# A change to a kernel

A Trainium2 kernel in Tile. Each change is traced through the code before it is run; then its result is given, and at the end why.

## The inputs

From the reference program:

~~~python
D_MODEL = 1024
BATCH = 1
SEQ = 256
DEPTH = 1
GRID_W = 64
CTX_LEN = 256
N_MIXERS = 2
M_HEADS = 4
M_DV = D_MODEL // M_HEADS
M_DK = M_DV // 2
M_CHUNK = 128
M_PROJ = 2 * M_HEADS * M_DK + 2 * M_HEADS * M_DV + 4 * M_HEADS
F_GROUPS = 8
F_GROUP_DIM = D_MODEL // F_GROUPS
FFN_DIM = 2816
CONV_W = 3
EPS = 1e-6
PLE_DIM = 256
MIX_WIDTH = D_MODEL
GDN_WIDTH = D_MODEL // 2
GDN_HEAD_DIM = 128
GDN_HEADS = GDN_WIDTH // GDN_HEAD_DIM
FOX_WIDTH = MIX_WIDTH - GDN_WIDTH
FOX_HEAD_DIM = 64
FOX_HEADS = FOX_WIDTH // FOX_HEAD_DIM
CONV_WIDTH = 4
CHUNK = 64
Q_BLOCK = 128
D_FF = -(-8 * D_MODEL // (3 * 256)) * 256
IN_SIZES = [3 * GDN_WIDTH, GDN_WIDTH, GDN_HEADS, GDN_HEADS, 3 * FOX_WIDTH, FOX_HEADS]
D_IN = sum(IN_SIZES)
IN_SPLITS = [sum(IN_SIZES[:i + 1]) for i in range(len(IN_SIZES) - 1)]
_drawn_inputs = setup_inputs
def setup_inputs(seed=0):
    out = dict(first_inputs(seed))
    for name, value in second_inputs(seed + 1).items():
        if name != "x":
            out[name + "_2"] = value
    return out
def setup_inputs(seed=0):
    import zlib
    import numpy as np
    out = dict(_drawn_inputs(seed))
    spreads = {}
    factors = {'ffn_conv_b': 6.832, 'ple_norm_w_2': 4.374}
    for name, (base, spread) in spreads.items():
        noise = np.random.default_rng([zlib.crc32(name.encode()), seed]).standard_normal(out[name].shape)
        drawn = base * np.exp(spread * noise) if base else spread * noise
        out[name] = __import__('jax').numpy.asarray(drawn.astype(out[name].dtype))
    for name, factor in factors.items():
        out[name] = (out[name] * factor).astype(out[name].dtype)
    return out
~~~

## The kernel

This version passes the check below. Parts that the changes do not touch are left out, as marked.

~~~python
from contextlib import ExitStack
import concourse.bass as bass
import concourse.tile as tile
from concourse import mybir
from concourse._compat import with_exitstack
F32 = mybir.dt.float32
F32R = mybir.dt.float32r
BF16 = mybir.dt.bfloat16
AF = mybir.ActivationFunctionType
ALU = mybir.AluOpType
AX = mybir.AxisListType
P = 128
D = 1024
EPS = 1e-6
NFF = 22
ROWS = {}
_o = 0
for _n, _w in (("post_mix", 1024), ("post_ffn", 1024), ("pre_ffn", 1024), ("ada_b", 6144), ("m_norm", 1024),
               ("m_b", 3088), ("attn_norm", 1024), ("ffn_norm", 1024), ("ple_norm", 1024), ("final", 1024),
               ("gdn_norm", 128), ("a_log", 4), ("dt", 4), ("fox_b", 8)):
    ROWS[_n] = (_o, _w)
    _o += _w
COLS = {}
# ... lines 24 to 27 left out
NCOLS = _o
CONSTS = {}
# ... lines 30 to 33 left out
NCONST = _o
HOME = {f"ada{_s}": "AD" for _s in (2, 3, 4, 5)}
for _n, _tags in (("M", "big16 kT qT mST mYC mNr s512 mN"), ("X", "ctx8 hmod hTch hTcl"), ("Y", "mCX mE msT mti mr selM kw"),
                  ("F", "fa ah al"),
                  ("W", "lev cv knT KQ AQ vb w512 gE gC gT gU gQ gu gS gr1 goi kdec og2 zg fq fk fv fP fPT selX cfr crow cpad"),
                  ("Q", "pTh pTl p_t pp")):
    for _t in _tags.split():
        HOME[_t] = _n
@with_exitstack
def tile_blocks(ctx: ExitStack, tc: tile.TileContext, A, out, dump=lambda *a: None):
    nc = tc.nc
    V, S, T, G = nc.vector, nc.scalar, nc.tensor, nc.gpsimd
    def pool(name, bufs=1, **kw):
        return ctx.enter_context(tc.tile_pool(name=name, bufs=bufs, **kw))
    cp = pool("cp")
    wp = pool("wp")
    sb = pool("sb")
    psA = pool("psA", bufs=4, space=bass.MemoryType.PSUM)
    psB = pool("psB", bufs=4, space=bass.MemoryType.PSUM)
    cnt, ph = [0], ["p0"]
    def nm(s):
        cnt[0] += 1
        return f"{ph[0]}_{s}_{cnt[0]}"
    scopes = {}
    def open_scope(name):
        cm = tc.tile_pool(name=name, bufs=1, reuse_waits="tile")
        scopes[name] = (cm, cm.__enter__())
    def close_scope(name):
        scopes.pop(name)[0].__exit__(None, None, None)
    def st(shape, tag, bufs=1, dt=F32):
        p = scopes[HOME[tag]][1] if tag in HOME else sb
        return p.tile(shape, dt, tag=tag, bufs=bufs, name=nm(tag))
    def pA():
        return psA.tile([P, 512], F32, tag="A", name=nm("A"))
    def pB():
        return psB.tile([P, 512], F32, tag="B", name=nm("B"))
    def mm(o, l, r, start, stop):
        T.matmul(o, l, r, start=start, stop=stop, skip_group_check=True)
    def row(name, lo=0, n=None):
        a, w = ROWS[name]
        return A["rows"][a + lo:a + lo + (w if n is None else n)].partition_broadcast(P)
    x_t = st([P, 2, D], "tok8", 3)
    open_scope("AD")
    open_scope("M")
    open_scope("X")
    ctx_t = st([P, 2, D], "ctx8")
    nc.sync.dma_start(out=x_t, in_=A["x"].rearrange("(t p) d -> p t d", p=P))
    cols = cp.tile([P, NCOLS], F32, name="cols")
    nc.sync.dma_start(out=cols, in_=A["cols"])
    kc = cp.tile([P, NCONST], F32, name="kc")
    nc.sync.dma_start(out=kc, in_=A["consts"])
    nc.sync.dma_start(out=ctx_t, in_=A["ctx"].rearrange("(t p) d -> p t d", p=P))
    def cst(name):
        a, w = CONSTS[name]
        return kc[:, a:a + w]
    def col(name, i=None):
        a, w = COLS[name]
        return cols[:, a:a + w] if i is None else cols[:, a + i:a + i + 1]
    ident = cst("ident")
    ones = cp.tile([P, 512], F32, name="ones")
    G.memset(ones, 1.0)
    mhalf = cp.tile([P, 16], F32, name="mhalf")
    G.memset(mhalf, -0.5)
    idb = cp.tile([P, P], BF16, name="idb")
    V.tensor_copy(idb, ident)
    mU3 = cp.tile([P, 3, P], BF16, name="mU3")
    mL3 = cp.tile([P, 3, P], BF16, name="mL3")
    mU4 = cp.tile([P, 4, P], BF16, name="mU4")
    for m3, src in ((mU3, "mU"), (mL3, "mL")):
        G.memset(m3[:, 1, :], 0.0)
        V.tensor_copy(m3[:, 0, :], cst(src))
        V.tensor_copy(m3[:, 2, :], cst(src))
    V.tensor_copy(mU4, cst("mU").unsqueeze(1).to_broadcast([P, 4, P]))
    def wload(src, n=1024):
        r = wp.tile([P, 1024], F32, tag="wr", bufs=4, name=nm("wr"))
        h = wp.tile([P, 1024], F32R, tag="wh", bufs=3, name=nm("wh"))
        l = wp.tile([P, 1024], F32R, tag="wl", bufs=3, name=nm("wl"))
        nc.sync.dma_start(out=r[:, :n], in_=src)
        S.copy(h[:, :n], r[:, :n])
        V.tensor_tensor(out=l[:, :n], in0=r[:, :n], in1=h[:, :n].bitcast(F32), op=ALU.subtract)
        return h, l
    def split(h, l, src):
        S.copy(h, src)
        V.tensor_tensor(out=l, in0=src, in1=h.bitcast(F32), op=ALU.subtract)
    def mm3(o, ah, al, bh, bl, start, stop):
        mm(o, ah, bh, start, False)
        mm(o, ah, bl, False, False)
        mm(o, al, bh, False, stop)
    def formA(accs, toks, h, l, j):
        for kk in range(2):
            k = 2 * j + kk
            w = slice(kk * 512, (kk + 1) * 512)
            for acc, (xh, xl, t) in zip(accs, toks):
                tk = slice(t * P, (t + 1) * P)
                mm3(acc, xh[:, k, tk], xl[:, k, tk], h[:, w], l[:, w], k == 0, k == 7)
    def formB(accs, hh, hl, h, l, j, opens):
        for kk in range(2):
            k = 2 * j + kk
            for f, o in enumerate(accs):
                w = slice(kk * 512 + f * P, kk * 512 + (f + 1) * P)
                mm(o, h[:, w], hh[:, k, :], k == 0 and opens[f], False)
                mm(o, h[:, w], hl[:, k, :], False, False)
                mm(o, l[:, w], hh[:, k, :], False, k == 7)
    def rstd_of(ss, n, scale, name="rs"):
        v = st([P, n], name + "_var", 3)
        V.tensor_scalar(out=v, in0=ss, scalar1=scale, scalar2=EPS, op0=ALU.mult, op1=ALU.add)
        r = st([P, n], name + "_rstd", 3)
        G.tensor_tensor(out=r, in0=v, in1=mhalf[:, :n], op=ALU.pow)
        return r
    def sumsq(src, acc):
        j = st([P, 1024], "junk", 1, BF16)
        S.activation(j[:, :src.free_size()], src, AF.Square, accum_out=acc)
    def newT():
        return (st([P, 8, 256], "hTh", 1, F32R), st([P, 8, 256], "hTl", 1, F32R))
    def transT(hh, hl, src, t):
        for half in range(2):
            pb = pB()
            for i in range(4):
                k = half * 4 + i
                T.transpose(pb[:, i * P:(i + 1) * P], src[:, k * P:(k + 1) * P], ident)
            o = slice(half * 4, half * 4 + 4)
            split(hh[:, o, t * P:(t + 1) * P], hl[:, o, t * P:(t + 1) * P], pb.rearrange("p (k t) -> p k t", k=4))
    def norm_T(xsrc, wbc, shbc=None):
        hh, hl = newT()
        for t in range(2):
            ss = st([P, 1], "nss", 4)
            sumsq(xsrc[:, t, :], ss)
            r = rstd_of(ss, 1, 1.0 / D, "n")
            xn = st([P, D], "xn", 2)
            V.scalar_tensor_tensor(out=xn, in0=xsrc[:, t, :], scalar=r, in1=wbc, op0=ALU.mult, op1=ALU.mult)
            if shbc is not None:
                G.tensor_tensor(out=xn, in0=xn, in1=shbc, op=ALU.add)
            transT(hh, hl, xn, t)
        return hh, hl
# ... lines 168 to 184 left out
    V.tensor_scalar(out=ce, in0=ce, scalar1=1.0, scalar2=None, op0=ALU.add)
    V.reciprocal(ce, ce)
    csil = cp.tile([P, 8, 2], F32, name="csil")
    V.tensor_tensor(out=csil.rearrange("p k c -> p (k c)"), in0=ce, in1=col("c"), op=ALU.mult)
    c4 = cp.tile([P, 8, 4], F32R, name="c4")
    split(c4[:, :, 0:2], c4[:, :, 2:4], csil)
    ph[0] = "xnT"
    xnT = st([P, 8, 512], "big16")
    for t, (src, tt) in enumerate(((ctx_t, 0), (ctx_t, 1), (x_t, 0), (x_t, 1))):
        ss = st([P, 1], "nss", 4)
# ... lines 195 to 197 left out
        V.tensor_scalar(out=xn, in0=src[:, tt, :], scalar1=r, scalar2=None, op0=ALU.mult)
# ... lines 199 to 201 left out
                k = half * 4 + i
                T.transpose(pb[:, i * P:(i + 1) * P], xn[:, k * P:(k + 1) * P], ident)
            V.tensor_copy(xnT[:, half * 4:half * 4 + 4, t * P:(t + 1) * P], pb.rearrange("p (k t) -> p k t", k=4))
    ph[0] = "ada0"
    mod_ps = [pA() for _ in range(4)]
    for k in range(8):
        for s in range(2):
            h, l = wload(A["ada_w"][k * P:(k + 1) * P, s * D:(s + 1) * D])
            for n in range(2):
                o = mod_ps[2 * s + n][0:4, :]
                w = slice(n * 512, (n + 1) * 512)
                mm(o, c4[:, k, :], h[:, w], k == 0, False)
                mm(o, c4[:, k, :], l[:, w], False, k == 7)
    modr = st([4, 2048], "ctx8")
    for i in range(4):
        V.tensor_copy(modr[:, i * 512:(i + 1) * 512], mod_ps[i][0:4, :])
# ... lines 218 to 223 left out
    V.tensor_tensor(out=mod, in0=modc[:, :, 0:2], in1=modc[:, :, 2:4], op=ALU.add)
    V.tensor_tensor(out=mod, in0=mod, in1=col("ada_b").unsqueeze(2).to_broadcast([P, 16, 2]), op=ALU.add)
    gs1 = st([P, 8, 2], "gs1")
    V.scalar_tensor_tensor(out=gs1, in0=mod[:, 8:16, :], scalar=1.0, in1=col("pre_mix").unsqueeze(2).to_broadcast([P, 8, 2]),
                           op0=ALU.add, op1=ALU.mult)
    hh, hl = newT()
    hc, hcl = st([P, 8, 256], "hTch", 1, F32R), st([P, 8, 256], "hTcl", 1, F32R)
# ... lines 231 to 238 left out
    ph[0] = "ada"
    adacc = {}
    def ada_acc(s):
        acc = st([P, D], f"ada{s}")
        for k in range(8):
            r = wp.tile([P, 1024], F32, tag="wr", bufs=4, name=nm("wr"))
            nc.sync.dma_start(out=r, in_=A["ada_w"][k * P:(k + 1) * P, s * D:(s + 1) * D])
            if k == 0:
                V.tensor_scalar(out=acc, in0=r, scalar1=csil[:, 0, 0:1], scalar2=None, op0=ALU.mult)
            else:
                V.scalar_tensor_tensor(out=acc, in0=r, scalar=csil[:, k, 0:1], in1=acc, op0=ALU.mult, op1=ALU.add)
        adacc[s] = acc
# ... lines 251 to 261 left out
            V.scalar_tensor_tensor(out=res[:, sl], in0=pb, scalar=1.0 if kind == "scale" else 0.0, in1=bb[:, sl],
                                   op0=ALU.add, op1=ALU.add)
# ... lines 264 to 266 left out
    ph[0] = "gates"
# ... lines 268 to 273 left out
    def small_proj(gwr, parts):
        ntok = 256 * len(parts)
        pg = pB()
        for i, (hh, hl) in enumerate(parts):
            o = pg[0:32, i * 256:(i + 1) * 256]
            for k in range(8):
                mm(o, gwr[:, k, :], hh[:, k, :], k == 0 and i == 0, False)
                mm(o, gwr[:, k, :], hl[:, k, :], False, k == 7)
        gr = st([32, 512], "xn", 2)
        V.tensor_copy(gr[:, :ntok], pg[0:32, :ntok])
        nt = ntok // P
        pt = pB()
        for t in range(nt):
            T.transpose(pt[:, t * 32:(t + 1) * 32], gr[:, t * P:(t + 1) * P], ident[0:32, 0:32])
        ga = st([P, nt, 32], "ga")
        V.tensor_copy(ga.rearrange("p a b -> p (a b)"), pt[:, :nt * 32])
        g = st([P, nt, 16], "gg")
        V.tensor_tensor(out=g, in0=ga[:, :, 0:16], in1=ga[:, :, 16:32], op=ALU.add)
        return g
    def log_sigmoid(dst, f, shape):
        na = st(shape, "ls_a", 2)
        V.scalar_tensor_tensor(out=na, in0=f, scalar=-1.0, in1=f, op0=ALU.mult, op1=ALU.min)
        S.activation(na, na, AF.Exp)
        S.activation(na, na, AF.Ln, bias=1.0)
        V.scalar_tensor_tensor(out=dst, in0=f, scalar=0.0, in1=na, op0=ALU.min, op1=ALU.subtract)
    gts = small_proj(gwr, [(hc, hcl), (hh, hl)])
    V.tensor_tensor(out=gts, in0=gts, in1=gb16.unsqueeze(1).to_broadcast([P, 4, 16]), op=ALU.add)
    lf = st([P, 4, 2, 4], "lf")
    log_sigmoid(lf, gts.rearrange("p t (a b c) -> p t a b c", a=2, b=2)[:, :, :, 1, :], [P, 4, 2, 4])
# ... lines 303 to 310 left out
    R = st([P, 512], "s512", 6)
# ... lines 312 to 314 left out
    CM = st([P, 512], "s512", 6)
    T1 = st([P, 512], "s512", 6)
    CN = st([P, 384], "mN")
    G.memset(T1, 0.0)
    G.memset(CN, 0.0)
    G.memset(Yt, 0.0)
    f4, b4 = slice(0, 4), slice(64, 68)
    lfF, lfB = slice(32, 36), slice(96, 100)
# ... lines 323 to 327 left out
        V.tensor_tensor(out=Yt[q, :], in0=R[q, :], in1=Bt[q, :], op=ALU.subtract)
# ... lines 329 to 334 left out
        V.tensor_scalar(out=T1[q, 0:256], in0=Yt[q, 0:256], scalar1=ce_, scalar2=None, op0=ALU.subtract)
        V.tensor_scalar(out=T1[q, 256:512], in0=CM[q, 256:512], scalar1=ce_, scalar2=-1.0, op0=ALU.subtract, op1=ALU.mult)
        V.scalar_tensor_tensor(out=T1[m, 256:512], in0=Bt[q, 256:512], scalar=-1.0, in1=CM[q, 256:512], op0=ALU.mult,
                               op1=ALU.subtract)
# ... lines 339 to 342 left out
    ST = st([P, 4, P], "mST")
# ... lines 344 to 346 left out
        T.transpose(pyt[:, t * P:(t + 1) * P], Yt[:, (2 + t) * P:(3 + t) * P], ident)
    YC = st([P, 2, P], "mYC")
    V.tensor_copy(YC.rearrange("p a b -> p (a b)"), pyt[:, 0:256])
    for q, ts3 in ((f4, (0, 1, 1)), (b4, (0, 0, 1))):
        for i, t in enumerate(ts3):
            V.tensor_copy(CN[q, i * P:(i + 1) * P], CM[q, 256 + t * P:256 + (t + 1) * P])
    CNr = st([P, 2, 384], "mNr", 1, F32R)
    split(CNr[:, 0, :], CNr[:, 1, :], CN)
    selc = st([P, 8], "selc")
    V.tensor_scalar(out=selc.rearrange("p (a b) -> p a b", a=2), in0=ident.rearrange("p (a b) -> p a b", a=2)[:, :, 0:4],
                    scalar1=-1.0, scalar2=None, op0=ALU.mult)
    ph[0] = "kvq"
    dk = P ** -0.5
    bk = st([P, 4], "bk")
    V.tensor_scalar(out=bk, in0=col("m_bqk")[:, 4:8], scalar1=dk, scalar2=None, op0=ALU.mult)
    kT = st([P, 4, 512], "kT")
    qT = st([P, 4, 256], "qT")
    acc = [pA() for _ in range(4)]
    for j in range(4):
        h, l = wload(A["m_in"][4 + j])
        formB([a[:, 0:256] for a in acc], hc, hcl, h, l, j, [True] * 4)
        formB([a[:, 256:512] for a in acc], hh, hl, h, l, j, [False] * 4)
    for f in range(4):
        S.activation(kT[:, f, :], acc[f], AF.Identity, bias=bk[:, f:f + 1], scale=dk)
    ada_acc(2)
    vx = st([P, 4, 4, 257], "big16")
    G.memset(vx[:, :, :, 256:257], 1.0)
# ... lines 374 to 376 left out
        acc = [pA() for _ in range(4)]
# ... lines 378 to 380 left out
        for t in range(4):
            V.tensor_tensor(out=vx[:, t, 2 * n:2 * n + 2, 0:256], in0=acc[t].rearrange("p (a b) -> p a b", a=2),
                            in1=bv[:, :512].rearrange("p (a b) -> p a b", a=2), op=ALU.add)
    acc = [pA() for _ in range(2)]
    for j in range(4):
        h, l = wload(A["m_in"][j])
        formB([acc[f // 2][:, (f % 2) * 256:(f % 2) * 256 + 256] for f in range(4)], hh, hl, h, l, j,
              [True, False, True, False])
    for f in range(4):
        S.activation(qT[:, f, :], acc[f // 2][:, (f % 2) * 256:(f % 2) * 256 + 256], AF.Identity, bias=col("m_bqk", f))
    dump("kT", kT.rearrange("p a b -> p (a b)"))
    dump("vx", vx.rearrange("p a b c -> p (a b c)"))
    ph[0] = "state"
    close_scope("X")
# ... lines 395 to 397 left out
    CX = st([P, 2, 4, 257], "mCX")
# ... lines 399 to 411 left out
                mm(pc[:, :257], kw[s, dr][:, h_, :], vx[:, s, h_, :], s == 0, s == 1)
            S.copy(CX[:, dr, h_, :], pc[:, :257])
    ph[0] = "mlo"
    og = st([P, 2, D], "tok8", 3)
    for n in range(2):
        bo = st([P, D], "bct", 2)
        nc.sync.dma_start(out=bo[:, :512], in_=row("m_b", 2048 + n * 512, 512))
        acc = [pA() for _ in range(2)]
        for j in range(4):
            h, l = wload(A["m_in"][16 + 4 * n + j])
            formA(acc, [(hh, hl, 0), (hh, hl, 1)], h, l, j)
        for t in range(2):
            V.tensor_tensor(out=og[:, t, n * 512:(n + 1) * 512], in0=acc[t], in1=bo[:, :512], op=ALU.add)
    hs = st([P, 2, D], "tok8", 3)
    rT = {}
    blk = {0: ((0, 0, 0), (1, 0, 1), (2, 1, 1)), 1: ((0, 0, 0), (1, 1, 0), (2, 1, 1))}
    for h_ in range(4):
        pS = pB()
        for s in range(2):
            mm(pS[:, s * 256:(s + 1) * 256], kT[:, h_, 256 + s * P:256 + (s + 1) * P], qT[:, h_, :], s == 0, True)
        for dr in range(2):
            pE = pB()
            sel = selM[:, 4 * dr + h_, :]
            mm(pE[:, 0:384], idb, (mU3, mL3)[dr].rearrange("p a b -> p (a b)"), True, False)
            mm(pE[:, 0:384], sel, CNr[:, 0, :], False, False)
            mm(pE[:, 0:384], sel, CNr[:, 1, :], False, True)
            E = st([P, 384], "mE", 2)
            cut = 256 if dr == 0 else 128
            ch = 64 * dr + h_
# ... lines 441 to 464 left out
                    V.tensor_scalar(out=ho, in0=r_[:, 0:256], scalar1=dd, scalar2=None, op0=ALU.mult)
                else:
                    V.scalar_tensor_tensor(out=ho, in0=r_[:, 0:256], scalar=dd, in1=ho, op0=ALU.mult, op1=ALU.add)
    ada_acc(4)
    ada_acc(3)
    ada_acc(5)
    ph[0] = "mln"
    mng = st([P, D], "bct", 2)
    nc.sync.dma_start(out=mng, in_=row("m_norm"))
    S.activation(og, og, AF.Sigmoid)
    for t in range(2):
        G.tensor_tensor(out=og[:, t, :], in0=og[:, t, :], in1=mng, op=ALU.mult)
    mh, ml = newT()
    for t in range(2):
        ss = st([P, 4], "mss", 2)
# ... lines 480 to 491 left out
    def proj2(name, hh, hl):
        acc = [[None, None], [None, None]]
        for n in range(2):
            for t in range(2):
                acc[t][n] = pA()
            for j in range(4):
                h, l = wload(A[name][4 * n + j])
                formA([acc[0][n], acc[1][n]], [(hh, hl, 0), (hh, hl, 1)], h, l, j)
        return acc
    ph[0] = "mout"
    x1 = post(proj2("m_out", mh, ml), gg1, x_t)
    dump("x1", x1.rearrange("p a b -> p (a b)"))
    ph[0] = "adafin"
# ... lines 505 to 509 left out
        acc = [[pA(), pA()], [pA(), pA()]]
        def do_up(c):
            pu, pg = pB(), pB()
            regs = [pu[:, 0:256], pu[:, 256:512], pg[:, 0:256], pg[:, 256:512]]
            for j in range(4):
                h, l = wload(A[up][4 * c + j])
                formB(regs, hh, hl, h, l, j, [True, False, True, False])
            a = act(c, pu, pg)
            ah = st([P, 2, 256], "ah", 2, F32R)
            al = st([P, 2, 256], "al", 2, F32R)
            split(ah.rearrange("p a b -> p (a b)"), al.rearrange("p a b -> p (a b)"), a)
            return ah, al
        def do_down(c, ah, al):
            for i in range(2):
                k = 2 * c + i
                h, l = wload(A[down][k])
                for t in range(2):
                    tk = slice(t * P, (t + 1) * P)
                    for n in range(2):
                        sl = slice(n * 512, (n + 1) * 512)
                        mm3(acc[t][n], ah[:, i, tk], al[:, i, tk], h[:, sl], l[:, sl], k == 0, k == NFF - 1)
# ... lines 531 to 553 left out
        V.tensor_tensor(out=a, in0=pu, in1=a, op=ALU.mult)
        return a
    ph[0] = "ffn1"
    hh, hl = norm_T(x1, gs2, sh2)
    x2 = post(ffn("ffn_up", "ffn_down", hh, hl, act1), gg2, x1)
    dump("x2", x2.rearrange("p a b -> p (a b)"))
    ph[0] = "n2"
    def bcrow(name):
        t = st([P, D], "bct", 2)
        nc.sync.dma_start(out=t, in_=row(name))
        return t
# ... lines 565 to 567 left out
    hh, hl = norm_T(x2, bcrow("attn_norm"))
# ... lines 569 to 572 left out
    ph[0] = "small2"
# ... lines 574 to 576 left out
    gnw = st([P, P], "gnw")
    nc.sync.dma_start(out=gnw, in_=row("gdn_norm"))
    ph[0] = "dec"
# ... lines 580 to 582 left out
    V.tensor_tensor(out=Gt, in0=sm[:, :, 0:4], in1=par[:, 4:8].unsqueeze(1).to_broadcast([P, 2, 4]), op=ALU.add)
    V.tensor_scalar(out=Gt, in0=Gt, scalar1=-1.0, scalar2=None, op0=ALU.mult)
    log_sigmoid(Gt, Gt, [P, 2, 4])
    V.tensor_tensor(out=Gt, in0=Gt, in1=ea.unsqueeze(1).to_broadcast([P, 2, 4]), op=ALU.mult)
    beta = st([P, 2, 4], "beta")
    S.activation(beta, sm[:, :, 4:8], AF.Exp, scale=-1.0)
    V.tensor_scalar(out=beta, in0=beta, scalar1=1.0, scalar2=None, op0=ALU.add)
    V.reciprocal(beta, beta)
    lfx = st([P, 2, 8], "lfx")
    V.tensor_tensor(out=lfx, in0=sm[:, :, 8:16], in1=par[:, 8:16].unsqueeze(1).to_broadcast([P, 2, 8]), op=ALU.add)
# ... lines 593 to 601 left out
    cf = st([P, 2, 8], "cf")
# ... lines 603 to 606 left out
    V.tensor_scalar(out=neg1, in0=eg1, scalar1=-1.0, scalar2=None, op0=ALU.mult)
    kd0 = st([P, 4], "kd0")
    V.tensor_tensor(out=kd0, in0=gcs[:, 1, 0:4], in1=gcs[:, 0, 0:4], op=ALU.subtract)
    S.activation(kd0, kd0, AF.Exp)
    ET = []
    for t in range(2):
        gr_ = st([P, 4, P], "w512", 4)
        V.tensor_tensor(out=gr_, in0=triF.unsqueeze(1).to_broadcast([P, 4, P]),
                        in1=Gt[:, t, :].unsqueeze(2).to_broadcast([P, 4, P]), op=ALU.mult)
# ... lines 616 to 618 left out
        e = st([P, 4, P], "gE", 2)
        S.activation(e.rearrange("p a b -> p (a b)"), pe, AF.Exp)
        ET.append(e)
    cpad = st([P, 2, 32], "cpad")
    G.memset(cpad, 0.0)
    V.tensor_copy(cpad[:, :, 0:8], cf)
    pcr = pB()
    for t in range(2):
        T.transpose(pcr[0:32, t * P:(t + 1) * P], cpad[:, t, :], ident)
    crow = st([32, 384], "crow")
    V.tensor_copy(crow[:, 0:128], pcr[0:32, 0:128])
    V.tensor_copy(crow[:, 128:384], pcr[0:32, 0:256])
    cfr = st([32, 2, 384], "cfr", 1, F32R)
    split(cfr[:, 0, :], cfr[:, 1, :], crow)
    selx = st([32, 8], "selx")
    V.tensor_scalar(out=selx, in0=ident[0:32, 0:8], scalar1=-1.0, scalar2=None, op0=ALU.mult)
    selX = st([32, 8, P], "selX", 1, F32R)
    S.copy(selX, selx.unsqueeze(2).to_broadcast([32, 8, P]))
    ph[0] = "conv"
    def inB(base):
        acc = [pA(), pA()]
        regs = [acc[f // 2][:, (f % 2) * 256:(f % 2) * 256 + 256] for f in range(4)]
        for j in range(4):
            h, l = wload(A["w_in"][base * 4 + j])
            formB(regs, hh, hl, h, l, j, [True, False, True, False])
        return regs
    def conv4(base):
        regs = inB(base)
# ... lines 647 to 656 left out
        return dst
    def toks(src, t):
        pb = pB()
        for h_ in range(4):
            T.transpose(pb[:, h_ * P:(h_ + 1) * P], src[:, h_, t * P:(t + 1) * P], ident)
        return pb
    def bc4(ap):
        return ap.unsqueeze(2).to_broadcast([P, 4, P])
    def v4(ap):
        return ap.rearrange("p (a b) -> p a b", a=4)
    def l2(pb, scale):
        ss = st([P, 4], "l2s", 4)
        for h_ in range(4):
            sumsq(pb[:, h_ * P:(h_ + 1) * P], ss[:, h_:h_ + 1])
        r = rstd_of(ss, 4, 1.0, "l")
        if scale != 1.0:
            V.tensor_scalar(out=r, in0=r, scalar1=scale, scalar2=None, op0=ALU.mult)
        o = st([P, 4, P], "w512", 4)
        V.tensor_tensor(out=o, in0=v4(pb), in1=bc4(r), op=ALU.mult)
        return o
    ck = conv4(1)
    knT = [st([P, 4, P], "knT", 2) for t in range(2)]
    KQ = [st([P, 4, 2, P], "KQ", 2) for t in range(2)]
    kdec = None
# ... lines 681 to 683 left out
        G.tensor_tensor(out=kb, in0=kn, in1=bc4(beta[:, t, :]), op=ALU.mult)
# ... lines 685 to 693 left out
    AQ = [st([P, 4, 2, P], "AQ", 2) for t in range(2)]
# ... lines 695 to 702 left out
    cv = conv4(2)
    vb = [st([P, 4, P], "vb", 2) for t in range(2)]
    for t in range(2):
        V.tensor_tensor(out=vb[t], in0=v4(toks(cv, t)), in1=bc4(beta[:, t, :]), op=ALU.mult)
    ph[0] = "inv"
    lev = st([P, 7, P], "lev", 1, BF16)
    nc.gpsimd.dma_start(out=lev, in_=A["lev"])
    U, Tm = [None, None], [None, None]
    def levmask(t, i, dst):
        G.tensor_tensor(out=dst, in0=AQ[t][:, :, 0, :], in1=lev[:, i, :].unsqueeze(1).to_broadcast([P, 4, P]), op=ALU.mult)
# ... lines 713 to 716 left out
        V.tensor_tensor(out=U[t], in0=ident.unsqueeze(1).to_broadcast([P, 4, P]), in1=c1, op=ALU.subtract)
        Tm[t] = st([P, 4, P], "gT", 3)
        S.copy(Tm[t].rearrange("p a b -> p (a b)"), toks(U[t], 0))
    for i in range(1, 7):
        for t in range(2):
# ... lines 722 to 726 left out
            Q = st([P, 4, P], "gQ", 2)
# ... lines 728 to 746 left out
    def mm4(lf_, rf_):
        pb = pB()
        for h_ in range(4):
            mm(pb[:, h_ * P:(h_ + 1) * P], lf_(h_), rf_(h_), h_ == 0, True)
        return pb
    def sc4(tag, bufs=1):
        return st([P, 4, P], tag, bufs)
    def fl(ap):
        return ap.rearrange("p a b -> p (a b)")
    ogzg = st([P, 2, D], "tok8", 3)
    o_g, zg = ogzg[:, :, 0:512], ogzg[:, :, 512:1024]
    ph[0] = "gdn"
    u0 = sc4("gu", 2)
    S.copy(fl(u0), mm4(lambda h: U[0][:, h, :], lambda h: vb[0][:, h, :]))
    S.copy(o_g[:, 0, :], mm4(lambda h: AQ[0][:, h, 1, :], lambda h: u0[:, h, :]))
    S1 = sc4("gT", 3)
    S.copy(fl(S1), mm4(lambda h: kdec[:, h, :], lambda h: u0[:, h, :]))
    pw = mm4(lambda h: KQ[1][:, h, 0, :], lambda h: S1[:, h, :])
    r1 = sc4("gC", 3)
    V.tensor_tensor(out=r1, in0=v4(pw), in1=bc4(neg1), op=ALU.mult)
    V.tensor_tensor(out=r1, in0=r1, in1=vb[1], op=ALU.add)
    u1 = sc4("gu", 2)
    S.copy(fl(u1), mm4(lambda h: U[1][:, h, :], lambda h: r1[:, h, :]))
    pin = mm4(lambda h: KQ[1][:, h, 1, :], lambda h: S1[:, h, :])
    oi = sc4("gC", 3)
    V.tensor_tensor(out=oi, in0=v4(pin), in1=bc4(eg1), op=ALU.mult)
    pout = mm4(lambda h: AQ[1][:, h, 1, :], lambda h: u1[:, h, :])
    V.tensor_tensor(out=o_g[:, 1, :], in0=pout, in1=fl(oi), op=ALU.add)
    dump("o_g", o_g)
    ph[0] = "z"
    acc = [pA(), pA()]
    for j in range(4):
        h, l = wload(A["w_in"][12 + j])
        formA(acc, [(hh, hl, 0), (hh, hl, 1)], h, l, j)
    for t in range(2):
        S.activation(zg[:, t, :], acc[t], AF.Silu)
        G.tensor_tensor(out=v4(zg[:, t, :]), in0=v4(zg[:, t, :]), in1=gnw.unsqueeze(1).to_broadcast([P, 4, P]), op=ALU.mult)
    ph[0] = "foxp"
    fqk = st([P, 2, 4, 256], "tok8", 3)
    fq, fk = fqk[:, 0], fqk[:, 1]
    regs = inB(4)
    for f in range(4):
        S.activation(fq[:, f, :], regs[f], AF.Copy, scale=0.125)
    regs = inB(5)
    for f in range(4):
        S.copy(fk[:, f, :], regs[f])
    fv = st([P, 2, 512], "fv")
    acc = [pA(), pA()]
    for j in range(4):
        h, l = wload(A["w_in"][24 + j])
        formA(acc, [(hh, hl, 0), (hh, hl, 1)], h, l, j)
    for t in range(2):
        S.copy(fv[:, t, :], acc[t])
    ph[0] = "fox"
    oT_h, oT_l = newT()
    for f in range(4):
        po = pA()
        for e in range(2):
            hd = 2 * f + e
            pl_ = slice(64 * e, 64 * e + 64)
            pS = pB()
            mm(pS[:, 0:384], idb, mL3.rearrange("p a b -> p (a b)"), True, False)
            mm(pS[:, 0:384], selX[:, hd, :], cfr[:, 0, :], False, False)
            mm(pS[:, 0:384], selX[:, hd, :], cfr[:, 1, :], False, False)
            mm(pS[:, 0:128], fq[pl_, f, 0:128], fk[pl_, f, 0:128], False, False)
            mm(pS[:, 128:384], fq[pl_, f, 128:256], fk[pl_, f, 0:256], False, True)
            mx = st([P, 2], "fmx", 4)
            V.tensor_reduce(out=mx[:, 0:1], in_=pS[:, 0:128], op=ALU.max, axis=AX.X)
            V.tensor_reduce(out=mx[:, 1:2], in_=pS[:, 128:384], op=ALU.max, axis=AX.X)
            V.tensor_tensor(out=mx, in0=mx, in1=cf[:, :, hd], op=ALU.add)
            nb = st([P, 2], "fnb", 4)
            V.tensor_tensor(out=nb, in0=cf[:, :, hd], in1=mx, op=ALU.subtract)
            Pr = st([P, 384], "fP", 2)
            sm_ = st([P, 2], "fsm", 4)
            S.activation(Pr[:, 0:128], pS[:, 0:128], AF.Exp, bias=nb[:, 0:1], accum_out=sm_[:, 0:1])
            S.activation(Pr[:, 128:384], pS[:, 128:384], AF.Exp, bias=nb[:, 1:2], accum_out=sm_[:, 1:2])
# ... lines 823 to 825 left out
            pt = pB()
            for b in range(3):
                T.transpose(pt[:, b * P:(b + 1) * P], Pr[:, b * P:(b + 1) * P], ident)
            PT = st([P, 384], "fPT", 2)
            V.tensor_copy(PT, pt[:, 0:384])
            vs = slice(64 * hd, 64 * hd + 64)
            mm(po[pl_, 0:256], fv[:, 0, vs], PT[:, 0:256], True, False)
            mm(po[pl_, 128:256], fv[:, 1, vs], PT[:, 256:384], False, True)
        split(oT_h[:, 4 + f, 0:256], oT_l[:, 4 + f, 0:256], po[:, 0:256])
    ph[0] = "gn"
    for t in range(2):
        ss = st([P, 4], "l2s", 4)
        for h_ in range(4):
            sumsq(o_g[:, t, h_ * P:(h_ + 1) * P], ss[:, h_:h_ + 1])
        r = rstd_of(ss, 4, 1.0 / P, "l")
        V.tensor_tensor(out=v4(o_g[:, t, :]), in0=v4(o_g[:, t, :]), in1=bc4(r), op=ALU.mult)
        V.tensor_tensor(out=o_g[:, t, :], in0=o_g[:, t, :], in1=zg[:, t, :], op=ALU.mult)
# ... lines 843 to 846 left out
    ph[0] = "wout"
    acc = proj2("w_out", oT_h, oT_l)
    def resid(acc, xres):
        xnew = st([P, 2, D], "tok8", 3)
        for t in range(2):
            for n in range(2):
                sl = slice(n * 512, (n + 1) * 512)
                V.tensor_tensor(out=xnew[:, t, sl], in0=acc[t][n], in1=xres[:, t, sl], op=ALU.add)
        return xnew
# ... lines 856 to 859 left out
    ph[0] = "ffn2"
    def act2(c, pu, pg):
        a = st([P, 512], "fa", 2)
        S.activation(a, pg, AF.Silu)
        V.tensor_tensor(out=a, in0=pu, in1=a, op=ALU.mult)
        return a
    hh, hl = norm_T(h2, bcrow("ffn_norm"))
    h3 = resid(ffn("gate_up", "w_down", hh, hl, act2), h2)
    dump("h3", h3.rearrange("p a b -> p (a b)"))
    ph[0] = "ple"
# ... lines 870 to 890 left out
    hh, hl = norm_T(h3, bcrow("ple_norm"))
    acc = proj2("ple_gate", hh, hl)
# ... lines 893 to 898 left out
        V.tensor_tensor(out=y, in0=y, in1=pp[:, t, :], op=ALU.mult)
        V.tensor_tensor(out=y, in0=y, in1=h3[:, t, :], op=ALU.add)
# ... lines 901 to 903 left out
        V.scalar_tensor_tensor(out=y, in0=y, scalar=r, in1=fw, op0=ALU.mult, op1=ALU.mult)
# ... lines 905 to 907 left out
    def nchunk(w):
        c = w.shape[1] // 512
        return np.ascontiguousarray(w.reshape(4, 2, 128, c, 512).transpose(3, 0, 2, 1, 4)).reshape(c * 4, 128, 1024)
    def pairs(w):
        return w.reshape(1024, 2, 11, 256).transpose(0, 2, 1, 3).reshape(1024, 5632)
    def cmaj(v, n):
        return v.reshape(n, 128).T
# ... lines 915 to 929 left out
    lev = [((p_ >> (l + 1)) == (f_ >> (l + 1))) & (((p_ >> l) & 1) == 0) & (((f_ >> l) & 1) == 1) for l in range(7)]
    consts = dict(ident=np.eye(128, dtype=f), mU=np.where(f_ >= p_, f(0), big), mL=np.where(f_ <= p_, f(0), big),
                  triF=(p_ <= f_).astype(f), triS=(p_ > f_).astype(f), lev=np.zeros((128, 0), f))
# ... lines 933 to 947 left out
def kernel(**inputs):
# ... lines 949 to 956 left out
    for name, a in laid.items():
        a = _np.ascontiguousarray(a)
        arrays[f"in_{name}_dram"] = a
        args[name] = nc.dram_tensor(f"in_{name}_dram", a.shape, _mybir.dt.from_np(a.dtype), kind="ExternalInput").ap()
    out = nc.dram_tensor("out_0_dram", (256, 1024), _mybir.dt.float32, kind="ExternalOutput").ap()
# ... lines 962 to 966 left out
~~~

## The check

Each version is built for the chip and then run in the instruction-level simulator with its race detector on. The run must end, and the outputs must be finite and agree with the reference within bounds. A version can fail by a data race, a semaphore race, a deadlock, NaN or inf, wrong values, a read of memory that it has not written, or a refusal by the build. The simulator fills memory that was never written with NaN and refuses most reads of bytes that still belong to an earlier tile. Tile gives a tile its slot at its first write; tiles of one tag take their slots in the order in which the code first writes them, while other ready work may be reordered; a deadlock over slots is found when the kernel is built. The race detector takes semaphore waits and drains, with what follows from them, as order. Queue order serves between TensorE's matmuls and transposes, except in the row-tile case below; on another engine it does not order a compute instruction's write after an earlier compute instruction's read, whatever the distance. It also counts as data races, when nothing orders them, two engines on one PSUM bank and 32-partition quadrant, reads included; two matmuls from different row tiles of one tiling mode into one bank and quadrant; and two Pool instructions in which different Q7 cores both read or both write the same 16 partitions, the cores being counted from each operand's start partition. A wait on an engine's compute instruction covers its earlier compute instructions. Most reads of SBUF or PSUM bytes last written under another tensor's name are refused, padding included.

## Change 1, to the kernel above

~~~diff
--- before.py
+++ after.py
@@ -56,7 +56,7 @@
         return f"{ph[0]}_{s}_{cnt[0]}"
     scopes = {}
     def open_scope(name):
-        cm = tc.tile_pool(name=name, bufs=1, reuse_waits="tile")
+        cm = tc.tile_pool(name=name, bufs=1, side="right", reuse_waits="tile")
         scopes[name] = (cm, cm.__enter__())
     def close_scope(name):
         scopes.pop(name)[0].__exit__(None, None, None)
@@ -77,12 +77,9 @@
     open_scope("M")
     open_scope("X")
     ctx_t = st([P, 2, D], "ctx8")
-    nc.sync.dma_start(out=x_t, in_=A["x"].rearrange("(t p) d -> p t d", p=P))
     cols = cp.tile([P, NCOLS], F32, name="cols")
     nc.sync.dma_start(out=cols, in_=A["cols"])
     kc = cp.tile([P, NCONST], F32, name="kc")
-    nc.sync.dma_start(out=kc, in_=A["consts"])
-    nc.sync.dma_start(out=ctx_t, in_=A["ctx"].rearrange("(t p) d -> p t d", p=P))
     def cst(name):
         a, w = CONSTS[name]
         return kc[:, a:a + w]
@@ -94,23 +91,19 @@
     G.memset(ones, 1.0)
     mhalf = cp.tile([P, 16], F32, name="mhalf")
     G.memset(mhalf, -0.5)
-    idb = cp.tile([P, P], BF16, name="idb")
-    V.tensor_copy(idb, ident)
-    mU3 = cp.tile([P, 3, P], BF16, name="mU3")
-    mL3 = cp.tile([P, 3, P], BF16, name="mL3")
-    mU4 = cp.tile([P, 4, P], BF16, name="mU4")
-    for m3, src in ((mU3, "mU"), (mL3, "mL")):
-        G.memset(m3[:, 1, :], 0.0)
-        V.tensor_copy(m3[:, 0, :], cst(src))
-        V.tensor_copy(m3[:, 2, :], cst(src))
-    V.tensor_copy(mU4, cst("mU").unsqueeze(1).to_broadcast([P, 4, P]))
-    def wload(src, n=1024):
-        r = wp.tile([P, 1024], F32, tag="wr", bufs=4, name=nm("wr"))
-        h = wp.tile([P, 1024], F32R, tag="wh", bufs=3, name=nm("wh"))
-        l = wp.tile([P, 1024], F32R, tag="wl", bufs=3, name=nm("wl"))
-        nc.sync.dma_start(out=r[:, :n], in_=src)
-        S.copy(h[:, :n], r[:, :n])
-        V.tensor_tensor(out=l[:, :n], in0=r[:, :n], in1=h[:, :n].bitcast(F32), op=ALU.subtract)
+    wpools, wi = [wp], [0]
+    def wraw(src, pl):
+        r = pl.tile([P, 1024], F32, tag="wr", bufs=4 if pl is wp else 3, name=nm("wr"))
+        nc.sync.dma_start(out=r, in_=src)
+        return r
+    def wload(src):
+        pl = wpools[wi[0] % len(wpools)]
+        wi[0] += 1
+        r = wraw(src, pl)
+        h = pl.tile([P, 1024], F32R, tag="wh", bufs=3, name=nm("wh"))
+        l = pl.tile([P, 1024], F32R, tag="wl", bufs=3, name=nm("wl"))
+        S.copy(h, r)
+        V.tensor_tensor(out=l, in0=r, in1=h.bitcast(F32), op=ALU.subtract)
         return h, l
     def split(h, l, src):
         S.copy(h, src)
@@ -188,6 +181,38 @@
     V.tensor_tensor(out=csil.rearrange("p k c -> p (k c)"), in0=ce, in1=col("c"), op=ALU.mult)
     c4 = cp.tile([P, 8, 4], F32R, name="c4")
     split(c4[:, :, 0:2], c4[:, :, 2:4], csil)
+    ph[0] = "ada0"
+    mod_ps = [pA() for _ in range(4)]
+    early = {0: lambda: nc.sync.dma_start(out=kc, in_=A["consts"]),
+             1: lambda: nc.sync.dma_start(out=ctx_t, in_=A["ctx"].rearrange("(t p) d -> p t d", p=P)),
+             3: lambda: nc.sync.dma_start(out=x_t, in_=A["x"].rearrange("(t p) d -> p t d", p=P))}
+    for k in range(8):
+        for s in range(2):
+            src = A["ada_w"][k * P:(k + 1) * P, s * D:(s + 1) * D]
+            if k % 2:
+                r = wraw(src, wp)
+            else:
+                h, l = wload(src)
+            for n in range(2):
+                ps = mod_ps[2 * s + n]
+                w = slice(n * 512, (n + 1) * 512)
+                if k % 2:
+                    mm(ps[0:2, :], csil[:, k, :], r[:, w], False, k == 7)
+                else:
+                    mm(ps[0:4, :], c4[:, k, :], h[:, w], k == 0, False)
+                    mm(ps[0:4, :], c4[:, k, :], l[:, w], False, False)
+        if k in early:
+            early[k]()
+    idb = cp.tile([P, P], BF16, name="idb")
+    V.tensor_copy(idb, ident)
+    mU3 = cp.tile([P, 3, P], BF16, name="mU3")
+    mL3 = cp.tile([P, 3, P], BF16, name="mL3")
+    mU4 = cp.tile([P, 4, P], BF16, name="mU4")
+    for m3, src in ((mU3, "mU"), (mL3, "mL")):
+        G.memset(m3[:, 1, :], 0.0)
+        V.tensor_copy(m3[:, 0, :], cst(src))
+        V.tensor_copy(m3[:, 2, :], cst(src))
+    V.tensor_copy(mU4, cst("mU").unsqueeze(1).to_broadcast([P, 4, P]))
     ph[0] = "xnT"
     xnT = st([P, 8, 512], "big16")
     for t, (src, tt) in enumerate(((ctx_t, 0), (ctx_t, 1), (x_t, 0), (x_t, 1))):
@@ -202,16 +227,7 @@
                 k = half * 4 + i
                 T.transpose(pb[:, i * P:(i + 1) * P], xn[:, k * P:(k + 1) * P], ident)
             V.tensor_copy(xnT[:, half * 4:half * 4 + 4, t * P:(t + 1) * P], pb.rearrange("p (k t) -> p k t", k=4))
-    ph[0] = "ada0"
-    mod_ps = [pA() for _ in range(4)]
-    for k in range(8):
-        for s in range(2):
-            h, l = wload(A["ada_w"][k * P:(k + 1) * P, s * D:(s + 1) * D])
-            for n in range(2):
-                o = mod_ps[2 * s + n][0:4, :]
-                w = slice(n * 512, (n + 1) * 512)
-                mm(o, c4[:, k, :], h[:, w], k == 0, False)
-                mm(o, c4[:, k, :], l[:, w], False, k == 7)
+    ph[0] = "ada1"
     modr = st([4, 2048], "ctx8")
     for i in range(4):
         V.tensor_copy(modr[:, i * 512:(i + 1) * 512], mod_ps[i][0:4, :])
@@ -296,6 +312,20 @@
         S.activation(na, na, AF.Exp)
         S.activation(na, na, AF.Ln, bias=1.0)
         V.scalar_tensor_tensor(out=dst, in0=f, scalar=0.0, in1=na, op0=ALU.min, op1=ALU.subtract)
+    ph[0] = "kvq"
+    dk = P ** -0.5
+    bk = st([P, 4], "bk")
+    V.tensor_scalar(out=bk, in0=col("m_bqk")[:, 4:8], scalar1=dk, scalar2=None, op0=ALU.mult)
+    kT = st([P, 4, 512], "kT")
+    qT = st([P, 4, 256], "qT")
+    acc = [pA() for _ in range(4)]
+    for j in range(4):
+        h, l = wload(A["m_in"][4 + j])
+        formB([a[:, 0:256] for a in acc], hc, hcl, h, l, j, [True] * 4)
+        formB([a[:, 256:512] for a in acc], hh, hl, h, l, j, [False] * 4)
+    for f in range(4):
+        S.activation(kT[:, f, :], acc[f], AF.Identity, bias=bk[:, f:f + 1], scale=dk)
+    ph[0] = "gates"
     gts = small_proj(gwr, [(hc, hcl), (hh, hl)])
     V.tensor_tensor(out=gts, in0=gts, in1=gb16.unsqueeze(1).to_broadcast([P, 4, 16]), op=ALU.add)
     lf = st([P, 4, 2, 4], "lf")
@@ -316,7 +346,6 @@
     T1 = st([P, 512], "s512", 6)
     CN = st([P, 384], "mN")
     G.memset(T1, 0.0)
-    G.memset(CN, 0.0)
     G.memset(Yt, 0.0)
     f4, b4 = slice(0, 4), slice(64, 68)
     lfF, lfB = slice(32, 36), slice(96, 100)
@@ -347,27 +376,18 @@
         T.transpose(pyt[:, t * P:(t + 1) * P], Yt[:, (2 + t) * P:(3 + t) * P], ident)
     YC = st([P, 2, P], "mYC")
     V.tensor_copy(YC.rearrange("p a b -> p (a b)"), pyt[:, 0:256])
-    for q, ts3 in ((f4, (0, 1, 1)), (b4, (0, 0, 1))):
+    CNr = st([P, 384], "mNr", 1, F32R)
+    S.copy(CNr, ones[:, 0:384])
+    for q, m, ts3 in ((f4, lfF, (0, 1, 1)), (b4, lfB, (0, 0, 1))):
         for i, t in enumerate(ts3):
             V.tensor_copy(CN[q, i * P:(i + 1) * P], CM[q, 256 + t * P:256 + (t + 1) * P])
-    CNr = st([P, 2, 384], "mNr", 1, F32R)
-    split(CNr[:, 0, :], CNr[:, 1, :], CN)
+        S.copy(CNr[q, :], CN[q, :])
+        V.tensor_tensor(out=CNr[m, :], in0=CN[q, :], in1=CNr[q, :].bitcast(F32), op=ALU.subtract)
     selc = st([P, 8], "selc")
-    V.tensor_scalar(out=selc.rearrange("p (a b) -> p a b", a=2), in0=ident.rearrange("p (a b) -> p a b", a=2)[:, :, 0:4],
-                    scalar1=-1.0, scalar2=None, op0=ALU.mult)
+    id4 = ident.rearrange("p (d q b) -> p d q b", d=2, q=2)
+    V.scalar_tensor_tensor(out=selc.rearrange("p (a b) -> p a b", a=2), in0=id4[:, :, 0, 0:4], scalar=-1.0,
+                           in1=id4[:, :, 1, 0:4], op0=ALU.mult, op1=ALU.subtract)
     ph[0] = "kvq"
-    dk = P ** -0.5
-    bk = st([P, 4], "bk")
-    V.tensor_scalar(out=bk, in0=col("m_bqk")[:, 4:8], scalar1=dk, scalar2=None, op0=ALU.mult)
-    kT = st([P, 4, 512], "kT")
-    qT = st([P, 4, 256], "qT")
-    acc = [pA() for _ in range(4)]
-    for j in range(4):
-        h, l = wload(A["m_in"][4 + j])
-        formB([a[:, 0:256] for a in acc], hc, hcl, h, l, j, [True] * 4)
-        formB([a[:, 256:512] for a in acc], hh, hl, h, l, j, [False] * 4)
-    for f in range(4):
-        S.activation(kT[:, f, :], acc[f], AF.Identity, bias=bk[:, f:f + 1], scale=dk)
     ada_acc(2)
     vx = st([P, 4, 4, 257], "big16")
     G.memset(vx[:, :, :, 256:257], 1.0)
@@ -381,6 +401,7 @@
         for t in range(4):
             V.tensor_tensor(out=vx[:, t, 2 * n:2 * n + 2, 0:256], in0=acc[t].rearrange("p (a b) -> p a b", a=2),
                             in1=bv[:, :512].rearrange("p (a b) -> p a b", a=2), op=ALU.add)
+        ada_acc(4 - n)
     acc = [pA() for _ in range(2)]
     for j in range(4):
         h, l = wload(A["m_in"][j])
@@ -388,6 +409,7 @@
               [True, False, True, False])
     for f in range(4):
         S.activation(qT[:, f, :], acc[f // 2][:, (f % 2) * 256:(f % 2) * 256 + 256], AF.Identity, bias=col("m_bqk", f))
+    ada_acc(5)
     dump("kT", kT.rearrange("p a b -> p (a b)"))
     dump("vx", vx.rearrange("p a b c -> p (a b c)"))
     ph[0] = "state"
@@ -412,16 +434,6 @@
                 mm(pc[:, :257], kw[s, dr][:, h_, :], vx[:, s, h_, :], s == 0, s == 1)
             S.copy(CX[:, dr, h_, :], pc[:, :257])
     ph[0] = "mlo"
-    og = st([P, 2, D], "tok8", 3)
-    for n in range(2):
-        bo = st([P, D], "bct", 2)
-        nc.sync.dma_start(out=bo[:, :512], in_=row("m_b", 2048 + n * 512, 512))
-        acc = [pA() for _ in range(2)]
-        for j in range(4):
-            h, l = wload(A["m_in"][16 + 4 * n + j])
-            formA(acc, [(hh, hl, 0), (hh, hl, 1)], h, l, j)
-        for t in range(2):
-            V.tensor_tensor(out=og[:, t, n * 512:(n + 1) * 512], in0=acc[t], in1=bo[:, :512], op=ALU.add)
     hs = st([P, 2, D], "tok8", 3)
     rT = {}
     blk = {0: ((0, 0, 0), (1, 0, 1), (2, 1, 1)), 1: ((0, 0, 0), (1, 1, 0), (2, 1, 1))}
@@ -433,8 +445,7 @@
             pE = pB()
             sel = selM[:, 4 * dr + h_, :]
             mm(pE[:, 0:384], idb, (mU3, mL3)[dr].rearrange("p a b -> p (a b)"), True, False)
-            mm(pE[:, 0:384], sel, CNr[:, 0, :], False, False)
-            mm(pE[:, 0:384], sel, CNr[:, 1, :], False, True)
+            mm(pE[:, 0:384], sel, CNr, False, True)
             E = st([P, 384], "mE", 2)
             cut = 256 if dr == 0 else 128
             ch = 64 * dr + h_
@@ -465,15 +476,24 @@
                     V.tensor_scalar(out=ho, in0=r_[:, 0:256], scalar1=dd, scalar2=None, op0=ALU.mult)
                 else:
                     V.scalar_tensor_tensor(out=ho, in0=r_[:, 0:256], scalar=dd, in1=ho, op0=ALU.mult, op1=ALU.add)
-    ada_acc(4)
-    ada_acc(3)
-    ada_acc(5)
+    ph[0] = "mlo2"
+    og = st([P, 2, D], "tok8", 3)
+    for n in range(2):
+        bo = st([P, D], "bct", 2)
+        nc.sync.dma_start(out=bo[:, :512], in_=row("m_b", 2048 + n * 512, 512))
+        acc = [pA() for _ in range(2)]
+        for j in range(4):
+            h, l = wload(A["m_in"][16 + 4 * n + j])
+            formA(acc, [(hh, hl, 0), (hh, hl, 1)], h, l, j)
+        for t in range(2):
+            V.tensor_tensor(out=og[:, t, n * 512:(n + 1) * 512], in0=acc[t], in1=bo[:, :512], op=ALU.add)
     ph[0] = "mln"
     mng = st([P, D], "bct", 2)
     nc.sync.dma_start(out=mng, in_=row("m_norm"))
-    S.activation(og, og, AF.Sigmoid)
-    for t in range(2):
-        G.tensor_tensor(out=og[:, t, :], in0=og[:, t, :], in1=mng, op=ALU.mult)
+    G.tensor_scalar(out=mng, in0=mng, scalar1=0.5, scalar2=None, op0=ALU.mult)
+    S.activation(og, og, AF.Tanh, scale=0.5)
+    for t in range(2):
+        V.scalar_tensor_tensor(out=og[:, t, :], in0=og[:, t, :], scalar=1.0, in1=mng, op0=ALU.add, op1=ALU.mult)
     mh, ml = newT()
     for t in range(2):
         ss = st([P, 4], "mss", 2)
@@ -619,21 +639,23 @@
         e = st([P, 4, P], "gE", 2)
         S.activation(e.rearrange("p a b -> p (a b)"), pe, AF.Exp)
         ET.append(e)
-    cpad = st([P, 2, 32], "cpad")
+    cfh = st([P, 2, 8], "cfh", 1, F32R)
+    S.copy(cfh, cf)
+    cpad = st([P, 2, 64], "cpad")
     G.memset(cpad, 0.0)
-    V.tensor_copy(cpad[:, :, 0:8], cf)
+    V.tensor_copy(cpad[:, :, 0:8], cfh.bitcast(F32))
+    V.tensor_tensor(out=cpad[:, :, 32:40], in0=cf, in1=cfh.bitcast(F32), op=ALU.subtract)
     pcr = pB()
     for t in range(2):
-        T.transpose(pcr[0:32, t * P:(t + 1) * P], cpad[:, t, :], ident)
-    crow = st([32, 384], "crow")
-    V.tensor_copy(crow[:, 0:128], pcr[0:32, 0:128])
-    V.tensor_copy(crow[:, 128:384], pcr[0:32, 0:256])
-    cfr = st([32, 2, 384], "cfr", 1, F32R)
-    split(cfr[:, 0, :], cfr[:, 1, :], crow)
-    selx = st([32, 8], "selx")
-    V.tensor_scalar(out=selx, in0=ident[0:32, 0:8], scalar1=-1.0, scalar2=None, op0=ALU.mult)
-    selX = st([32, 8, P], "selX", 1, F32R)
-    S.copy(selX, selx.unsqueeze(2).to_broadcast([32, 8, P]))
+        T.transpose(pcr[0:64, t * P:(t + 1) * P], cpad[:, t, :], ident)
+    cfr = st([P, 384], "cfr", 1, F32R)
+    S.copy(cfr, ones[:, 0:384])
+    S.copy(cfr[0:64, 0:128], pcr[0:64, 0:128])
+    S.copy(cfr[0:64, 128:384], pcr[0:64, 0:256])
+    selx = st([P, 8], "selx")
+    V.scalar_tensor_tensor(out=selx, in0=ident[:, 0:8], scalar=-1.0, in1=ident[:, 32:40], op0=ALU.mult, op1=ALU.subtract)
+    selX = st([P, 8, P], "selX", 1, F32R)
+    S.copy(selX, selx.unsqueeze(2).to_broadcast([P, 8, P]))
     ph[0] = "conv"
     def inB(base):
         acc = [pA(), pA()]
@@ -704,6 +726,26 @@
     vb = [st([P, 4, P], "vb", 2) for t in range(2)]
     for t in range(2):
         V.tensor_tensor(out=vb[t], in0=v4(toks(cv, t)), in1=bc4(beta[:, t, :]), op=ALU.mult)
+    ph[0] = "foxp"
+    fq = st([P, 2, 4, 256], "tok8", 3)
+    G.memset(fq[64:128, 0], 0.0)
+    G.memset(fq[0:64, 1], 0.0)
+    regs = inB(4)
+    for f in range(4):
+        for e in range(2):
+            pl_ = slice(64 * e, 64 * e + 64)
+            S.activation(fq[pl_, e, f, :], regs[f][pl_, :], AF.Copy, scale=0.125)
+    fk = st([P, 4, 256], "fk")
+    regs = inB(5)
+    for f in range(4):
+        S.copy(fk[:, f, :], regs[f])
+    fv = st([P, 2, 512], "fv")
+    acc = [pA(), pA()]
+    for j in range(4):
+        h, l = wload(A["w_in"][24 + j])
+        formA(acc, [(hh, hl, 0), (hh, hl, 1)], h, l, j)
+    for t in range(2):
+        S.copy(fv[:, t, :], acc[t])
     ph[0] = "inv"
     lev = st([P, 7, P], "lev", 1, BF16)
     nc.gpsimd.dma_start(out=lev, in_=A["lev"])
@@ -773,30 +815,6 @@
     pout = mm4(lambda h: AQ[1][:, h, 1, :], lambda h: u1[:, h, :])
     V.tensor_tensor(out=o_g[:, 1, :], in0=pout, in1=fl(oi), op=ALU.add)
     dump("o_g", o_g)
-    ph[0] = "z"
-    acc = [pA(), pA()]
-    for j in range(4):
-        h, l = wload(A["w_in"][12 + j])
-        formA(acc, [(hh, hl, 0), (hh, hl, 1)], h, l, j)
-    for t in range(2):
-        S.activation(zg[:, t, :], acc[t], AF.Silu)
-        G.tensor_tensor(out=v4(zg[:, t, :]), in0=v4(zg[:, t, :]), in1=gnw.unsqueeze(1).to_broadcast([P, 4, P]), op=ALU.mult)
-    ph[0] = "foxp"
-    fqk = st([P, 2, 4, 256], "tok8", 3)
-    fq, fk = fqk[:, 0], fqk[:, 1]
-    regs = inB(4)
-    for f in range(4):
-        S.activation(fq[:, f, :], regs[f], AF.Copy, scale=0.125)
-    regs = inB(5)
-    for f in range(4):
-        S.copy(fk[:, f, :], regs[f])
-    fv = st([P, 2, 512], "fv")
-    acc = [pA(), pA()]
-    for j in range(4):
-        h, l = wload(A["w_in"][24 + j])
-        formA(acc, [(hh, hl, 0), (hh, hl, 1)], h, l, j)
-    for t in range(2):
-        S.copy(fv[:, t, :], acc[t])
     ph[0] = "fox"
     oT_h, oT_l = newT()
     for f in range(4):
@@ -806,10 +824,9 @@
             pl_ = slice(64 * e, 64 * e + 64)
             pS = pB()
             mm(pS[:, 0:384], idb, mL3.rearrange("p a b -> p (a b)"), True, False)
-            mm(pS[:, 0:384], selX[:, hd, :], cfr[:, 0, :], False, False)
-            mm(pS[:, 0:384], selX[:, hd, :], cfr[:, 1, :], False, False)
-            mm(pS[:, 0:128], fq[pl_, f, 0:128], fk[pl_, f, 0:128], False, False)
-            mm(pS[:, 128:384], fq[pl_, f, 128:256], fk[pl_, f, 0:256], False, True)
+            mm(pS[:, 0:384], selX[:, hd, :], cfr, False, False)
+            mm(pS[:, 0:128], fq[:, e, f, 0:128], fk[:, f, 0:128], False, False)
+            mm(pS[:, 128:384], fq[:, e, f, 128:256], fk[:, f, 0:256], False, True)
             mx = st([P, 2], "fmx", 4)
             V.tensor_reduce(out=mx[:, 0:1], in_=pS[:, 0:128], op=ALU.max, axis=AX.X)
             V.tensor_reduce(out=mx[:, 1:2], in_=pS[:, 128:384], op=ALU.max, axis=AX.X)
@@ -832,6 +849,14 @@
             mm(po[pl_, 0:256], fv[:, 0, vs], PT[:, 0:256], True, False)
             mm(po[pl_, 128:256], fv[:, 1, vs], PT[:, 256:384], False, True)
         split(oT_h[:, 4 + f, 0:256], oT_l[:, 4 + f, 0:256], po[:, 0:256])
+    ph[0] = "z"
+    acc = [pA(), pA()]
+    for j in range(4):
+        h, l = wload(A["w_in"][12 + j])
+        formA(acc, [(hh, hl, 0), (hh, hl, 1)], h, l, j)
+    for t in range(2):
+        S.activation(zg[:, t, :], acc[t], AF.Silu)
+        G.tensor_tensor(out=v4(zg[:, t, :]), in0=v4(zg[:, t, :]), in1=gnw.unsqueeze(1).to_broadcast([P, 4, P]), op=ALU.mult)
     ph[0] = "gn"
     for t in range(2):
         ss = st([P, 4], "l2s", 4)
~~~

### Trace

Step 1, the hunks in order.
- `open_scope`: scopes get `side="right"`.
- Loads of `x`, `consts`, `ctx` leave the head; `idb`, `mU3`, `mL3`, `mU4` leave it too. `wload` loses `n`; `wraw` and `wpools=[wp]` appear (tags wr, wh, wl).
- `ada0` moves ahead of `xnT`; odd k use one fp32 matmul into `ps[0:2]`; the three loads sit in `early`.
- The old `ada0` loop goes; kT's projection moves before `small_proj` (tag A, four banks).
- The `CN` memset goes; `CNr` becomes one [P,384] tile, residue on rows 32 and 96; `selc` takes both.
- `ada_acc(3..5)` move into kvq. `og` moves after the h_ loop; Sigmoid becomes Tanh.
- `cpad` is 64 wide; `cfr`, `selx`, `selX` span 128 partitions.
- `foxp` moves before `inv`, with `fq` zero-padded (tok8) and `fk` a tile of its own (W).
- `fox` matmuls take full partitions; `z` moves from before `foxp` to after `fox`.

Step 2, `ada0`. Do the banks accumulate properly? At k=0, `mm(ps[0:4, :], c4[:, k, :], h[:, w], k == 0, False)` starts the group: bits cleared over the bank and quadrant, rows 0 to 3 overwritten. Its l term adds. At k=1, `csil[:, k, :]` gives M=2, so rows 0 and 1 gain the unsplit fp32 product, without start. k=4 adds to four rows. At k=7 the odd branch adds and stops. The later fold adds columns 0:2 to 2:4, so the even low parts join and the odd products count once. Every matmul is on TensorE in order, at the same row position. The sum is right.

Step 3, the delayed loads. Is `kc` read before its load? `ident` is only an access pattern; the first printed read, `V.tensor_copy(idb, ident)`, follows the loop, after k=0 issued the load. `ctx_t` and `x_t` load at k=1 and k=3, before `xnT`. Lines 168 to 184 are left out and not guessed at. In tag ctx8, `ctx_t` is first written before `modr`, and its readers precede `modr`. No printed read comes too early. The four `mod_ps` banks stay held through `xnT`, whose printed transposes go to `pb`; its allocation is left out.

Step 4, `CN` and `CNr`. Are unwritten rows of `CN` read? The printed reads are `S.copy(CNr[q, :], CN[q, :])` and the subtract with `in0=CN[q, :]`. For q=0:4 the three copies fill columns 0:128, 128:256, 256:384; for 64:68 the same. All bytes that those read are written. `CNr` is filled with ones first, then rows 0:4 and 64:68 with the high part and 32:36 and 96:100 with the residue. Inputs share quadrant 0, or quadrant 2. `id4` splits the columns as 64d+32q+b, so `selc` column 4d+b holds -1 on rows 64d+b and 64d+32+b and zero elsewhere, where ones times zero vanish. The dot product is -(high+low), as before.

Step 5, `og`. Sigmoid(v) equals 0.5(1+tanh(v/2)). `mng` is halved on Pool, then `(og+1)*mng`. The values agree. `hs` now precedes `og` in tok8: `x_t`, `hs`, `og` fill three slots, and `hs` is written without needing `og`.

Step 6, `cfr`. `cpad` columns 0:8 take high, 32:40 the remainder, the rest zero. Transposed, rows 0:64 of `pcr` carry them; `cfr` rows 64:128 stay ones. `selx` is -1 on row hd and row 32+hd, zero on rows 64 and up. The sum matches the former two matmuls, and every row read is written.

Step 7, `fq`. The memsets zero partitions 64:128 for e=0 and 0:64 for e=1; the activations fill the other halves at start partitions 0 and 64. The 128-row contraction then has zeros for the other head. `fk` is written over all four f. The tok8 order is x2, `fq`, `ogzg`: three slots, with x1 already spent in `post`. That order fits.

Step 8, `z` after `fox`. Which slot does `oT_h` take? `newT` is `st([P, 8, 256], "hTh", 1, F32R)` and the same for hTl: one slot per tag, neither in HOME, so both in `sb`. The occupant is `hh, hl = norm_T(x2, bcrow("attn_norm"))`. Its readers include `formA(acc, [(hh, hl, 0), (hh, hl, 1)], h, l, j)` under `ph[0] = "z"`. Formerly all of them preceded the first write of `oT_h`. Now `split(oT_h[:, 4 + f, 0:256], oT_l[:, 4 + f, 0:256], po[:, 0:256])` comes first in the code, and that first write (f=0) needs the slot that `hh` gives up only after the last z matmul.

Step 9. Can the scheduler rescue this by running z's ready work ahead of the stalled split? Other ready work may be reordered, so z has to be shown blocked too. z writes `acc = [pA(), pA()]`, tag A, four buffers. fox takes `po = pA()` once per f: po0, po1, po2, po3, all earlier in that tag than z's `acc`.
- f=0: po0 is written by `mm(po[pl_, 0:256], ...)`; its only reader is the split, stalled on hTh.
- f=1: po1 takes a second bank; its split writes the same `oT_h`, stalled.
- f=3: po3 takes the fourth bank. None is released, since each release needs its split.
z's acc[0] needs a fifth bank in first-write order, so it waits for a po, and each po waits for a split. The splits wait for the release of `hh`, which waits for z's `formA`. The circle is hTh slot → z matmuls → bank of tag A → po release → split → hTh slot. Even if earlier A tiles were freed at once, four pos fill four banks. The hTl tag closes the same way.

Step 10, correction check. Could `hh` be rebound to another tile between n2 and z in left-out lines? `inB` and `formA` in foxp use the same names, and every printed producer is `newT`, with the one slot; nothing printed releases it sooner.

Step 11, the rest. `wload` without `n` suits every printed call, since none passes it. Right-side scopes keep the same opening and closing order; W's growth is small (fk 4096 B plus 256 B, less 3072 B) and the total cannot be formed.

Step 12, weighing. Steps 2 to 7 close on values and writes. Steps 8 and 9 give a cycle over slots that no reordering breaks, because first-write order in tag A is fixed and all four banks are held. It would be met when the kernel is built, before anything runs. The forecast is a deadlock.

Verdict before the run: it deadlocks (chance of passing: 3 in 100).

### Result

The version deadlocked.

~~~text
DeadlockException: Deadlock detected!
Tile ple_bct_1490_8057 (needed by I-8058, InstDMACopy from kernel.py::583) is waiting for a slot of tag 'bct' of pool 'sb' (bufs=2); all of that tag's slots are held by ffn2_bct_1155_5925, ple_bct_1445_7859.
Tile z_wh_1108_5704 (needed by I-5706, InstTensorCopy from kernel.py::105) is waiting for a slot of tag 'wh' of pool 'wp' (bufs=3); all of that tag's slots are held by z_wh_1099_5650, z_wh_1102_5668, z_wh_1105_5686.
Tile wout_wr_1137_5824 (needed by I-5825, InstDMACopy from kernel.py::97) is waiting for a slot of tag 'wr' of pool 'wp' (bufs=4); all of that tag's slots are held by wout_wr_1128_5770, wout_wr_1131_5788, wout_wr_1134_5806, z_wr_1107_5702.
Tile fox_hTh_1034_5424 (needed by I-5479, InstTensorCopy from kernel.py::109) is waiting for a slot of tag 'hTh' of pool 'sb' (bufs=1); all of that tag's slots are held by n2_hTh_734_4020.
Tile z_A_1096_5646 (needed by I-5654, InstMatmult from kernel.py::71) is waiting for a slot of tag 'A' of pool 'psA' (bufs=4); all of that tag's slots are held by fox_A_1036_5426, fox_A_1051_5481, fox_A_1066_5536, fox_A_1081_5591.
If the tiles on a line above must be live at the same time, raise bufs= for their tag or give some of them another tag.
  line 987, in kernel: with _tile.TileContext(nc) as tc:
~~~

## Trying a fix

Steps 8 and 9 found it: fox_hTh_1034 waits on n2_hTh_734, and z_A_1096 on fox_A_1036, 1051, 1066 and 1081. The bct, wh and wr lines are followers. z's `formA` must precede the fox splits; moving z back also costs no second hTh slot.

~~~diff
--- before.py
+++ after.py
@@ -816,4 +816,12 @@
     V.tensor_tensor(out=o_g[:, 1, :], in0=pout, in1=fl(oi), op=ALU.add)
     dump("o_g", o_g)
+    ph[0] = "z"
+    acc = [pA(), pA()]
+    for j in range(4):
+        h, l = wload(A["w_in"][12 + j])
+        formA(acc, [(hh, hl, 0), (hh, hl, 1)], h, l, j)
+    for t in range(2):
+        S.activation(zg[:, t, :], acc[t], AF.Silu)
+        G.tensor_tensor(out=v4(zg[:, t, :]), in0=v4(zg[:, t, :]), in1=gnw.unsqueeze(1).to_broadcast([P, 4, P]), op=ALU.mult)
     ph[0] = "fox"
     oT_h, oT_l = newT()
@@ -850,12 +858,4 @@
             mm(po[pl_, 128:256], fv[:, 1, vs], PT[:, 256:384], False, True)
         split(oT_h[:, 4 + f, 0:256], oT_l[:, 4 + f, 0:256], po[:, 0:256])
-    ph[0] = "z"
-    acc = [pA(), pA()]
-    for j in range(4):
-        h, l = wload(A["w_in"][12 + j])
-        formA(acc, [(hh, hl, 0), (hh, hl, 1)], h, l, j)
-    for t in range(2):
-        S.activation(zg[:, t, :], acc[t], AF.Silu)
-        G.tensor_tensor(out=v4(zg[:, t, :]), in0=v4(zg[:, t, :]), in1=gnw.unsqueeze(1).to_broadcast([P, 4, P]), op=ALU.mult)
     ph[0] = "gn"
     for t in range(2):
~~~

With z ahead of fox, its two A tiles come before the four `po` tiles, and every printed reader of the old hTh and hTl tiles precedes the first split. No tile or byte is added, and `foxp` stays early. The risk is what the deadlock hid: a race around the moved loads or the half-partition memsets of `fq`, or a left-out reader. Steps 2 to 7 make wrong values unlikely. Chance of passing: 83 in 100.

The patched version passed the check.

The pass confirms that the deadlock is gone and that no second fault lay behind it; the patched version was not run on a chip. The patch cures the fault, and gives up `z` after `fox`, with any overlap that order allowed. "z's `formA` must precede the fox splits" is too strong: tiles of their own for `oT_h` and `oT_l` would also break the circle, for 16384 B per partition. No hunk was tested alone.

## Why change 1 failed

The deciding rule is that a tile takes its slot at its first write, in code order within a tag, and that a stalled write keeps the tiles it reads alive. It comes from the buffer counts in the code and the stated first-write order. Before the change, `z` stood ahead of `oT_h`'s first write, so the last readers of `hh` never waited for a bank that `fox` held.

On a chip. The build stops while the instructions are being ordered, so no program exists and nothing reaches a chip.

The trace in hindsight. The forecast was right, and by the real cause; steps 8 and 9 decided it. Recounted, step 11's growth holds: `fk` 4096 B plus 256 B for `cpad`, less 3072 B, which is `crow` 1536 B and the halved `cfr` 1536 B; the patched version adds nothing to it and built, so the total fits. Step 10's doubt about a rebound `hh` is settled by the holder of the hTh slot that the message names, an `n2` tile. Step 3 rested partly on the left-out lines 168 to 184, and step 7's "x1 already spent in `post`" on left-out `post`; the patched version met no fault at either. The values argued in steps 2 to 7 were run in the patched version, which passed, though no hunk was tested by itself.

To carry over. When a block that reads a tile is moved behind the first write of the next tile of the same one-buffer tag, that write waits for the block, so count the slots, PSUM banks included, that the stalled writers keep held against those that the block needs in order to run ahead of them.
